# A change to a kernel

A Trainium2 kernel in raw Bass. Each change is traced through the code before it is run; then its result is given, and at the end why.

## The inputs

From the reference program:

~~~python
D_MODEL = 1024
BATCH = 1
SEQ = 1024
DEPTH = 1
DEC_BATCH = 8
DEC_SEQ = 4
PAST_LEN = 2048
PAGE_SIZE = 128
ATT_HEADS = 8
ATT_HEAD_DIM = 64
KV_HEADS = 2
ATT_GROUP = ATT_HEADS // KV_HEADS
ATT_WIDTH = ATT_HEADS * ATT_HEAD_DIM
ROPE_THETA = 500000.0
ATT_ROPE_DIMS = ATT_HEAD_DIM // 4
IDX_HEADS = 8
IDX_DIM = 64
IDX_ROPE_DIMS = IDX_DIM // 4
TOPK_MAX = 256
Q_BLOCK = 128
RET_HEADS = 4
RET_HEAD_DIM = 128
RET_WIDTH = RET_HEADS * RET_HEAD_DIM
RET_ROPE_THETA = 10000.0
RET_CHUNK = 128
MIX_WIDTH = ATT_WIDTH + RET_WIDTH
PEER_HEADS = 8
PEER_NKEYS = 128
PEER_EXPERTS = PEER_NKEYS * PEER_NKEYS
PEER_KEY_DIM = 128
PEER_HALF = PEER_KEY_DIM // 2
PEER_TOPK = 16
PEER_BLOCK = 128
NORM_EPS = 1e-6
GN_EPS = 1e-6
IN_SPLITS = (ATT_WIDTH, KV_HEADS * ATT_HEAD_DIM, KV_HEADS * ATT_HEAD_DIM,
             IDX_HEADS * IDX_DIM, IDX_DIM, IDX_HEADS,
             RET_WIDTH, RET_WIDTH, RET_WIDTH, RET_WIDTH)
IN_WIDTH = sum(IN_SPLITS)
F32 = jnp.float32
def setup_inputs(seed: int = 0) -> dict:
    key = jax.random.key(seed)
    ks = jax.random.split(key, 20)
    n_pages = PAST_LEN // PAGE_SIZE
    n_used = DEC_BATCH * n_pages
    n_phys = n_used + (n_used + 3) // 4
    perm = jax.random.permutation(ks[0], n_phys)[:n_used]
    page_table = perm.reshape(DEC_BATCH, n_pages).astype(jnp.int32)
    nrm = jax.random.normal
    return {
        'x_prompt': nrm(ks[1], (BATCH, SEQ, D_MODEL), F32),
        'x_sample': nrm(ks[2], (DEC_BATCH, DEC_SEQ, D_MODEL), F32),
        'cache_k': nrm(ks[3], (DEPTH, n_phys, PAGE_SIZE, KV_HEADS, ATT_HEAD_DIM), F32),
        'cache_v': nrm(ks[4], (DEPTH, n_phys, PAGE_SIZE, KV_HEADS, ATT_HEAD_DIM), F32),
        'cache_idx_k': nrm(ks[5], (DEPTH, n_phys, PAGE_SIZE, IDX_DIM), F32),
        'state_ret': nrm(ks[6], (DEPTH, DEC_BATCH, RET_HEADS, RET_HEAD_DIM, RET_HEAD_DIM), F32),
        'page_table': page_table,
        'norm_attn_w': 1.0 + 0.02 * nrm(ks[7], (DEPTH, D_MODEL), F32),
        'w_in': nrm(ks[8], (DEPTH, D_MODEL, IN_WIDTH), F32) * D_MODEL ** -0.5,
        'ret_gn_w': 1.0 + 0.02 * nrm(ks[9], (DEPTH, RET_WIDTH), F32),
        'w_out': nrm(ks[10], (DEPTH, MIX_WIDTH, D_MODEL), F32) * MIX_WIDTH ** -0.5,
        'norm_ffn_w': 1.0 + 0.02 * nrm(ks[11], (DEPTH, D_MODEL), F32),
        'peer_w_q': nrm(ks[12], (DEPTH, D_MODEL, PEER_HEADS * PEER_KEY_DIM), F32) * D_MODEL ** -0.5,
        'peer_sub_keys_1': nrm(ks[13], (DEPTH, PEER_NKEYS, PEER_HALF), F32) * PEER_HALF ** -0.5,
        'peer_sub_keys_2': nrm(ks[14], (DEPTH, PEER_NKEYS, PEER_HALF), F32) * PEER_HALF ** -0.5,
        'peer_u': nrm(ks[15], (DEPTH, PEER_EXPERTS, D_MODEL), F32) * D_MODEL ** -0.5,
        'peer_v': nrm(ks[16], (DEPTH, PEER_EXPERTS, D_MODEL), F32) * PEER_HEADS ** -0.5,
        'final_norm_w': 1.0 + 0.02 * nrm(ks[17], (D_MODEL,), F32),
    }
def setup_inputs(seed=0):
    import zlib
    import numpy as np
    out = dict(_drawn_inputs(seed))
    spreads = {}
    factors = {'ret_gn_w': 8.938, 'final_norm_w': 23.421, 'norm_ffn_w': 10.518, 'cache_k': 2.831}
    for name, (base, spread) in spreads.items():
        noise = np.random.default_rng([zlib.crc32(name.encode()), seed]).standard_normal(out[name].shape)
        drawn = base * np.exp(spread * noise) if base else spread * noise
        out[name] = jnp.asarray(drawn.astype(out[name].dtype))
    for name, factor in factors.items():
        out[name] = (out[name] * factor).astype(out[name].dtype)
    return out
~~~

## The kernel

This version passes the check below. Parts that the changes do not touch are left out, as marked.

~~~python
from contextlib import ExitStack
import numpy as np
import concourse.bass as bass
from concourse import mybir
F32 = mybir.dt.float32
I32 = mybir.dt.int32
U32 = mybir.dt.uint32
BF16 = mybir.dt.bfloat16
ALU = mybir.AluOpType
ACT = mybir.ActivationFunctionType
AX = mybir.AxisListType
P = 128
D = 1024
KC = D // P
# ... lines 15 to 19 left out
TILES = SEQ // P
SAMPLE = TILES
# ... lines 22 to 26 left out
PASS = {t: p for p, tiles in enumerate(PASSES) for t in tiles}
EARLY = 2
EARLY_TILES = [t for tiles in PASSES[:EARLY] for t in tiles]
WBUF = 6
HA, HD, KVH = 8, 64, 2
HI = 8
HR, RD = 4, 128
# ... lines 34 to 40 stand in the diff
PH, PK, NKEY, EXPERTS = 8, 16, 128, 128 * 128
SLOTS = PH * PK
CAND = PK + (PK - 1) * PK // 2
RING = 8
# ... lines 45 to 52 left out
SL = PAST + NS
LOGG = [float(np.log1p(-(2.0 ** (-5.0 - h)))) for h in range(HR)]
def constants():
# ... lines 56 to 63 left out
    def decay(n, same):
# ... lines 65 to 71 left out
        qd = np.broadcast_to(np.exp(lg[:, None] * (within[None, :] + 1))[None], (P, HR, n))
# ... lines 73 to 99 left out
    s128[:, 128:384] = np.broadcast_to(np.eye(NB)[:, :, None], (NB, NB, NT)).reshape(1, -1)
# ... lines 101 to 105 left out
def claims(what, t, part):
# ... lines 107 to 140 left out
    elif what == "slogits":
# ... lines 142 to 149 left out
    elif what == "nT":
        names += [("nT", t, h) for h in range(2 if t < TILES else 1)]
# ... lines 152 to 179 left out
def psum_plan(schedule):
    names = [name for what, t, part in schedule for name in claims(what, t, part)]
    return {name: (k % 4, k // 4) for k, name in enumerate(names)}
def long_plan(schedule):
    front, back = [], []
    for what, t, part in schedule:
# ... lines 186 to 197 left out
    plan = {name: (4, k) for k, name in enumerate(front)}
    plan.update({name: (5, k) for k, name in enumerate(back)})
    return plan
TURNED = ("qiT", "qaT", "qrT", "krT")
class Step:
    def __init__(self, what, t, part, on="", cost=0.0, after=0, lag=1.2):
        self.entry = (what, t, part)
        self.on, self.cost, self.after, self.lag = on, cost, after, lag
def front_steps(t):
    w = (t + 1) / TILES
    if t < TILES:
        nch = (t + 4) // 4
        steps = [Step("load", t, 0, "", 0, 1, 8.0)]
        steps += [Step("turn", t, i, "P", 0.8, 1 if i == 0 else 0) for i in range(4)]
        if t >= 2:
            order = [(c, h) for c in range(nch) for h in range(HI)]
            for k, part in enumerate(order):
                steps.append(Step("score", t, part, "P", 0.9, 1 if k == 0 else 0))
                if k:
                    steps.append(Step("scored", t, order[k - 1], "D", 0.75, 3 if k > 1 else 2, 0.3))
            steps.append(Step("scored", t, order[-1], "D", 0.75, 2, 0.3))
        steps += [Step("decay", t, 0, "P", 1.2), Step("decayed", t, 0, "D", 2.3, 1, 0.3), Step("hold", t, 0, "P", 2.4, 1, 0.5),
# ... lines 220 to 226 stand in the diff
        for h in range(HA + 3):
            cost = (1.8 * w if h < HA else 0) + (1.5 * w if 2 <= h < HA + 2 else 0) + (2.4 * w if h >= 3 else 0)
            if 1 <= h <= HA:
                steps.append(Step("soften", t, h - 1, "D", 0.4 + 1.4 * w, 1, 0.8 + w))
            steps.append(Step("attend", t, h, "P", cost, 0 if h < 2 else 3 if h <= HA else 1, 0.4 + 1.2 * w))
        steps += [Step("mixed", t, 0, "D", 1.0, 1, 0.3)]
    else:
        steps = [Step("load", t, 0, "", 0, 1, 12.0), Step("sheads", t, 0, "P", 3.0, 1, 2.5), Step("spad", t, 0, "D", 4.0, 2, 0.3),
                 Step("sdecay", t, 0, "P", 1.2, 2), Step("sdecayed", t, 0, "D", 4.5, 1, 0.3), Step("sret", t, 0, "P", 10.0, 1, 0.5)]
# ... lines 236 to 240 left out
        steps += [Step("sstored", t, 0, "D", 0.2, 0, 0.3)]
        steps += [Step("retained", t, 0, "D", 2.3), Step("retained", t, 1, "D", 2.2), Step("retained", t, 2, "D", 2.6)]
        steps += [Step("sturn", t, 0, "P", 2.3), Step("sspread", t, 0, "D", 2.6, 1, 0.3), Step("swi", t, 0, "P", 2.8, 1, 0.4),
                  Step("swiT", t, 0, "D", 1.6, 1, 12.0)]
# ... lines 245 to 253 stand in the diff
                steps += [Step("slogits", t, (b, c), "P", 2.0, 1, 1.2) for b in range(4, 8) for c in range(6)]
            for c in range(6):
                if c < 5:
                    steps += [Step("smask", t, (g, c), "P", 1.0, 0 if c else 1, 0.4)]
# ... lines 258 to 264 left out
def back_steps(t):
    n = heads_of(t)
    steps = [Step("resid", t, 0, "", 0, 0, 4.0)]
    for j in range(CHUNKS):
# ... lines 269 to 271 left out
        if j % 4 == 3:
            steps.append(Step("add", t, j // 4, "D", 0.8, 1, 4.0 if j == 3 else 0.3))
    steps += [Step("norm", t, k, "D", (4.4, 1.6, 1.6)[k], 0, 0.3) for k in range(3)]
    steps += [Step("pack", t, 0, "", 0, 1, 0.0), Step("nT", t, 0, "P", 3.0, 1, 1.8)]
# ... lines 276 to 283 left out
def project_steps(p):
    tiles = PASSES[p]
    steps = [Step("fetch", tiles[0], p, "", 0, 1, 9.0)] if p >= EARLY else []
    for t in tiles[len(tiles) * (p < EARLY):]:
        steps.append(Step("rows", t, 0, "P", 2.6, len(steps), 1.8))
        steps.append(Step("scale", t, 0, "D", 5.0, len(steps), 0.3))
# ... lines 290 to 303 left out
class Stream:
    def __init__(self, steps, begins, length):
        self.steps, self.at, self.ends = steps, 0, [0.0]
        work = [e.cost + 0.3 for e in steps]
        total = sum(work)
# ... lines 309 to 312 left out
    def head(self):
        return self.steps[self.at] if self.at < len(self.steps) else None
    def ready(self):
        e = self.head()
        back = max(self.at + 1 - e.after, 0) if e.after else 0
        return self.ends[min(back, self.at)] if e.after else 0.0
    def advance(self, end):
        self.ends.append(max(self.ends[-1], end))
        self.at += 1
# ... lines 322 to 324 left out
def make_schedule():
    s = [(what, t, 0) for t in PASSES[0] for what in ("rows", "scale")]
    for n in range(PIECES):
# ... lines 328 to 334 left out
        if n + 2 in EARLY_TILES:
            s += [("rows", n + 2, 0), ("scale", n + 2, 0)]
# ... lines 337 to 340 left out
    for t, (begins, ends) in enumerate(FRONT_DUE):
# ... lines 342 to 348 left out
    chosen, keyed, mixed, seeded, finished, kept = {}, {}, {}, {}, {}, {}
# ... lines 350 to 352 left out
    def arrival(t, k):
# ... lines 354 to 356 left out
        free = max(chosen[t], projected[0]) + LATENCY
# ... lines 358 to 372 left out
    def candidates():
        for kind, stream in heads():
# ... lines 375 to 387 left out
            if what == "nT" and len(kept) > len(finished):
                continue
            if what == "resid":
                if t not in mixed or (t and t - 1 not in seeded) or (t >= 2 and t - 2 not in finished):
                    continue
                ready = max(ready, mixed[t], seeded.get(t - 1, 0.0))
            yield e.on, ready, stream.due[stream.at], kind
        t, k = dot
        if t in chosen and projected:
            at = arrival(t, k)
            if at is not None:
                yield "D", at, t * PERIOD + PERIOD * k / units(0), "unit"
        t, k = pair
        if t in chosen and t not in seeded:
            yield "P", kept.get(t - 1, 0.0), -1e9, "seed"
# ... lines 403 to 409 stand in the diff
                yield "D", kept[t], (t + 1.15) * PERIOD, "finish"
            elif not blocked(("frow", t, 0)):
                yield "P", scaled[t] - 2.0, -1e8, "frow"
    while len(finished) <= TILES:
# ... lines 414 to 424 left out
        if kind in ("front", "back", "project"):
# ... lines 426 to 429 left out
            listed.add(e.entry)
# ... lines 431 to 437 left out
            turned[0] += what == "nT"
# ... lines 439 to 445 left out
            elif stream.head() is None:
                chosen[t] = end
# ... lines 448 to 461 left out
        elif kind == "seed":
            s.append(("seed", pair[0], 0))
            clock["P"] = seeded[pair[0]] = start + 1.8
        elif kind == "sums":
# ... lines 466 to 471 left out
            if k + 1 == units(t):
                s.append(("ycopy", t, 0))
                kept[t] = clock["P"] + 1.8
                pair = (t + 1, 0)
        else:
            t = len(finished)
            s.append(("finish", t, int(t in scaled)))
            listed.add(s[-1])
# ... lines 480 to 484 left out
def build(nc, x_p, x_s, cache_k, cache_v, cache_ik, state_in, pages, w_in, w_out, w_q, sk, uv,
          cols, c_rope, c_main, c_dec, c_s32, c_s128, c_fold,
          y_p, y_s, k_p, v_p, ik_p, st_p, k_s, v_s, ik_s, st_s):
    schedule = make_schedule()
    short, long = psum_plan(schedule), long_plan(schedule)
    kept_no = {e[1:]: k for k, e in enumerate(e for e in schedule if e[0] == "keep")}
    kept_by = [max(k for e, k in kept_no.items() if PASS[e[0]] == p) + 1 for p in range(len(PASSES))]
    pieces = [e[1:] for e in schedule if e[0] == "piece" and e[1]]
    piece_no = {e: k for k, e in enumerate(pieces)}
    turned_at = {e: k for k, e in enumerate(e for e in pieces if e[1] < ROTATED)}
    stores = [0] * HCS
    stored_by, passed = [], {}
    for k, (t, n) in enumerate(pieces):
        stores[k % HCS] += 1 + 2 * (n == 2) + (n == 5)
        stored_by.append(stores[k % HCS])
        passed[PASS[t]] = list(stores)
    rope_by = [16 * (1 + max(tiles[-1] + 1 - len(EARLY_TILES), 0)) for tiles in PASSES]
    score_no = {n[1:]: k for k, n in enumerate(n for n in short if n[0] == "score")}
    turned_no = {n[1:]: k for k, n in enumerate(n for n in short if n[0] == "pT")}
    def column(t, s):
        return HALF * (s % 2) + s // 2 if t < TILES else s
    def rows(t):
        return P if t < TILES else NS
    def x_of(t):
        return x_p[t * P:(t + 1) * P, :] if t < TILES else x_s
    with ExitStack() as ctx:
        def sb(name, shape, dt=F32):
            return ctx.enter_context(nc.sbuf_tensor(name, shape, dt))
# ... lines 513 to 516 left out
        weights = sb("weights", [P, 128 * 256])
        main = sb("main", [P, 344])
        dec = sb("dec", [P, 1024])
        keysT = sb("keysT", [P, 256])
        state = sb("state", [P, HR, RD])
        kv = sb("kv", [P, 2048 + SL])
        Hb = sb("Hb", [P, INW])
        spare = sb("spare", [P, 2048 + SL])
        mid = sb("mid", [P, 2, 512])
        ahead = sb("ahead", [P, 2, D])
        h1 = sb("h1", [P, D])
        xp = sb("xp", [P, 2, 2, D])
        eid = sb("eid", [P, 2, SLOTS], I32)
        gate = sb("gate", [P, 2, PH, PK])
        diag = sb("diag", [P, 4, HALF])
        rt = sb("rt", [P, 2, P])
        colw = sb("colw", [P, 28])
        tiny = sb("tiny", [P, 64])
        nmx = sb("nmx", [P, 8])
# ... lines 536 to 542 stand in the diff
        coef = sb("coef", [P, 8])
        xa = [weights[:, 12288 + 1024 * i:12288 + 1024 * (i + 1)] for i in range(2)]
        wch = [weights[:, 16384 + 2048 * i:16384 + 2048 * (i + 1)] for i in range(3)]
        chunked = "p (k n) -> p k n"
# ... lines 547 to 549 left out
        for tiles in PASSES[EARLY:]:
            for k, t in enumerate(tiles):
                xa.append(Hb[:, 1024 * k:1024 * (k + 1)])
                xT.append(spare[:, 1024 * k:1024 * k + KC * rows(t)].rearrange(chunked, k=KC))
                rot.append(spare[:, 2304 + 144 * k:2304 + 144 * (k + 1)])
        first_hc = [weights[:, 31248 + 256 * i:31248 + 256 * (i + 1)] for i in range(HCS)]
        later_hc = [spare[:, 2736 + 256 * i:2736 + 256 * (i + 1)] for i in range(HCS)]
# ... lines 557 to 567 left out
        nT = weights[:, 11264:12288].rearrange("p (k n) -> p k n", k=KC)
# ... lines 569 to 580 left out
        iota16 = main[:, 128:144]
# ... lines 582 to 591 left out
        gathered_v = [G, spare[:, 2048:4096]]
        scs = kv[0:NS, 2048:2048 + SL]
        qaT = spare[:, 0:1024].rearrange("p (h n) -> p h n", h=HA)
        qiT = spare[:, 2048:3072].rearrange("p (h n) -> p h n", h=HI)
        qrT, krT = (spare[:, 512 * k:512 * (k + 1)].rearrange("p (g n) -> p g n", g=4) for k in (2, 3))
        S = spare[:, 2048:2048 + SL]
        so = spare[:, 0:256].rearrange("p (g n) -> p g n", g=2)
# ... lines 599 to 602 left out
        knew = sb("knew", [P, 2, NS])
        pt = sb("pt", [P, NB], I32)
        ptf = sb("ptf", [P, NB])
        gi = sb("gi", [P, NB], I32)
        qiS = spare[:, 0:512].rearrange("p (a b h t) -> p a b h t", a=2, b=NB, h=HA)
        qaS = spare[:, 512:768].rearrange("p (b h t) -> p b h t", b=NB, h=HA)
        qrS = spare[:, 512:640].rearrange("p (h n) -> p h n", h=HR)
        krS = spare[:, 640:768].rearrange("p (h n) -> p h n", h=HR)
        wi_new = spare[:, 768:832]
        wi_past = spare[:, 1024:2048].rearrange("p (b q n) -> p b q n", b=NB, q=P // NS)
        positive = [kv[:, 2048:2560], kv[:, 2560:3072], kv[:, 3072:3136]]
# ... lines 614 to 621 stand in the diff
        full = [sem(f"full{i}") for i in range(6)]
        free = [sem(f"free{i}") for i in range(6)]
        def where(name):
            return short[name] if name in short else long[name]
# ... lines 626 to 665 left out
        cut_ready = sem("cut_ready")
        counted = sem("counted")
# ... lines 668 to 675 left out
        chosen = sem("chosen")
        wout_in = [sem(f"wout_in{i}") for i in range(4)]
        out_used = sem("out_used")
        y_kept = sem("y_kept")
        packed = sem("packed")
        seeded = sem("seeded")
# ... lines 682 to 687 left out
        y_out = sem("y_out")
        sconsts_in = sem("sconsts_in")
        stored = sem("stored")
        dve_chain = sem("dve_chain")
# ... lines 692 to 713 left out
        def _(sp):
# ... lines 715 to 756 left out
            for what, t, part in schedule:
# ... lines 758 to 848 left out
                elif what == "resid":
                    if t:
                        sp.wait_ge(seeded, t)
# ... lines 852 to 860 left out
                elif what == "pick" and part == 7 and t < TILES:
                    sp.wait_ge(chosen, t + 1)
# ... lines 863 to 873 left out
                elif what == "finish" and part:
                    copied(sp, ("wfin", t, 1))
                    sp.dma_start(y_p[t * P:t * P + R, :] if t < TILES else y_s, ykeep[0:R, :]).then_inc(y_out, 16)
            sp.wait_ge(y_out, 16 * (TILES + 1))
# ... lines 878 to 880 left out
        def _(pe):
# ... lines 882 to 892 left out
            def piece(t, n):
# ... lines 894 to 901 left out
                else:
                    rhs = []
                    for h in (2 * n, 2 * n + 1):
                        src, done, count = half_buffer(p, h)
                        pe.wait_ge(done, count)
# ... lines 907 to 1074 left out
            def seed(t, part):
# ... lines 1076 to 1082 left out
                mm.then_inc(seeded, 1)
# ... lines 1084 to 1183 left out
            def slogits(t, part):
# ... lines 1185 to 1206 left out
            def smask(t, part):
                g, c = part
                pe.wait_ge(mask_ready, SAMPLE + 1)
# ... lines 1210 to 1249 left out
        def _(dve):
            V = nc.vector
            count = [0]
            def link(ins):
                count[0] += 1
                ins.then_inc(dve_chain, 1)
                dve.wait_ge(dve_chain, count[0])
            def tt(o, a, b, op):
                link(V.tensor_tensor(o, a, b, op))
            def inverse_root(dst, src, R, w):
                y, a = tiny[0:R, 58:58 + w], tinyb[0:R, 0:w]
                link(V.tensor_scalar(y.bitcast(I32), src.bitcast(I32), -0.5, float(0x5F3759DF), ALU.mult, ALU.add))
                for k in range(3):
# ... lines 1263 to 1265 left out
                    if k < 2:
                        tt(y, y, a, ALU.mult)
                return V.tensor_tensor(dst, y, a, ALU.mult)
            def inverse_rms(dst, src, R):
# ... lines 1270 to 1273 left out
                link(V.scalar_tensor_tensor(tiny[0:R, 22:23], tiny[0:R, 20:21], tiny[0:R, 20:21], tiny[0:R, 21:22], ALU.mult, ALU.add))
                link(V.tensor_scalar(tiny[0:R, 22:23], tiny[0:R, 22:23], EPS, None, ALU.add))
# ... lines 1276 to 1282 left out
            def rotate(h, c0, n, hd, half, cos, sin, R):
                x = h[0:R, c0:c0 + n * hd].rearrange("p (n d) -> p n d", n=n)
                x1, x2 = x[:, :, 0:half], x[:, :, half:2 * half]
                cb = cos[0:R, None, :].broadcast_to((R, n, half))
                sb_ = sin[0:R, None, :].broadcast_to((R, n, half))
# ... lines 1288 to 1293 left out
                return V.tensor_tensor(x2, x2, s1, ALU.add)
            def turn_piece(h, c, t, n):
# ... lines 1296 to 1304 left out
                if n == 5:
# ... lines 1306 to 1308 left out
                    return V.tensor_copy(twice.rearrange("p (a d) -> p a d", a=2), h[0:R, None, c:c + HD].broadcast_to((R, 2, HD)))
# ... lines 1310 to 1332 left out
            def retained(t, part):
# ... lines 1334 to 1336 left out
                if part == 0:
# ... lines 1338 to 1340 left out
                    link(V.tensor_scalar(tiny[0:R, 32:36], ms[:, :, 1], EPS, None, ALU.add))
# ... lines 1342 to 1357 left out
            def decayed(t, part):
# ... lines 1359 to 1366 left out
                V.tensor_tensor(kr, kr, main[:, 272:276, None].broadcast_to((P, HR, RD)), ALU.mult).then_inc(kd_ready, 1)
            def carried(t, part):
                b = filled(dve, ("state", t))
                for h in range(HR):
                    ins = V.scalar_tensor_tensor(state[:, h, :], state[:, h, :], float(np.exp(LOGG[h] * P)),
                                                 b[:, h * RD:(h + 1) * RD], ALU.mult, ALU.add)
# ... lines 1373 to 1377 left out
            def scored(t, part):
# ... lines 1379 to 1386 left out
                else:
                    V.scalar_tensor_tensor(d, mid[:, m % 2, 0:w], wi, d, ALU.mult, ALU.add).then_inc(relu_used, 1)
                dve.wait_ge(relu_used, m + 1)
                if c == t // 4 and h == HI - 1:
                    tt(sc[:, t * P:(t + 1) * P], sc[:, t * P:(t + 1) * P], causal, ALU.add)
            def topk(t, part):
# ... lines 1393 to 1428 stand in the diff
                        link(V.memset(sc[:, 0:t * P], 0.0))
                    V.tensor_scalar(sc[:, t * P:(t + 1) * P], causal, -1.0, -BIG, ALU.is_lt, ALU.mult).then_inc(mask_ready, 1)
# ... lines 1431 to 1443 stand in the diff
                        link(V.tensor_tensor(limit, limit, step, ALU.max))
                        link(V.tensor_scalar(compared(t), a, limit, 0.0, ALU.is_ge, ALU.add, accum_out=count))
                        link(V.tensor_scalar(step, count, float(TOPK), CHOSEN, ALU.is_lt, ALU.mult))
                        link(V.scalar_tensor_tensor(limit, limit, step, low, ALU.add, ALU.max))
                        return
                    if part == 1:
                        link(V.tensor_scalar(compared(t), a, limit, 0.0, ALU.is_gt, ALU.add, accum_out=count))
                        link(V.tensor_scalar(count, count, -1.0, float(TOPK), ALU.mult, ALU.add))
                        return
                    c = w * (part - 2) if t == SAMPLE else 0
                    x = a[:, c:c + w]
                    if t == SAMPLE or part == 2:
                        link(V.tensor_scalar(tied, x, limit, None, ALU.is_equal))
                        if c:
                            link(V.tensor_copy(step, ties[:, w - 1:w]))
                        link(V.tensor_tensor_scan(ties, tied, tied, step if c else 0.0, ALU.add, ALU.max))
                    if t == SAMPLE or part == 3:
                        link(V.scalar_tensor_tensor(tied, ties, count, tied, ALU.is_gt, ALU.mult))
                        link(V.scalar_tensor_tensor(tied, x, limit, tied, ALU.is_lt, ALU.max))
                        ins = V.tensor_scalar(x, tied, -BIG, None, ALU.mult)
                    if part < (5 if t == SAMPLE else 3):
                        if t == SAMPLE:
# ... lines 1466 to 1469 left out
            def soften(t, h):
# ... lines 1471 to 1473 left out
                for c in range(nch):
                    w = min(512, (t + 1) * P - 512 * c)
                    b = filled(dve, ("logit", t, h, c))
                    ins = V.tensor_tensor_reduce(S[:, 1024 * (h % 2) + 512 * c:1024 * (h % 2) + 512 * c + w], b[:, 0:w],
                                                 sc[:, 512 * c:512 * c + w], 1.0, -3.0e38, ALU.add, ALU.max,
# ... lines 1479 to 1486 left out
            def mixed(t, part):
# ... lines 1488 to 1491 left out
                release(V.tensor_tensor(dst, o[:, :].rearrange("p (h d) -> p h d", h=HA),
                                        tiny[:, 50:58, None].broadcast_to((P, HA, HD)), ALU.mult), ("att", t))
                released(dve, ("att", t))
                V.memset(tiny[0:1, 36:37], 0.0).then_inc(mix_ready, 1)
            def add(t, n):
# ... lines 1497 to 1499 left out
                release(V.tensor_tensor(h1[0:R, 512 * n:512 * (n + 1)], b[0:R, :], h1[0:R, 512 * n:512 * (n + 1)], ALU.add), ("out", t, n))
# ... lines 1501 to 1516 left out
            def top16(groups):
                last = [0] * len(groups)
                for step in range(5):
                    for k, (vals, idxs, a) in enumerate(groups):
                        if step:
                            dve.wait_ge(dve_chain, last[k])
                        half = slice(0, 8) if step < 3 else slice(8, 16)
                        if step in (0, 3):
                            ins = V.max(vals[:, half], a)
                        elif step == 2:
# ... lines 1527 to 1530 left out
                        count[0] += 1
                        last[k] = count[0]
                dve.wait_ge(dve_chain, count[0])
# ... lines 1534 to 1536 left out
            def cand(t, part):
# ... lines 1538 to 1542 left out
                V.tensor_tensor(c3[:, :, 0:PK], v4[:, :, 0, 0:1].broadcast_to((P, nh, PK)), v4[:, :, 1, :], ALU.add)
                tt(c4, v4[:, :, 0, 1:PK, None].broadcast_to((P, nh, PK - 1, PK // 2)),
                   v4[:, :, 1, None, 0:PK // 2].broadcast_to((P, nh, PK - 1, PK // 2)), ALU.add)
            def best(t, i):
                nh = heads_of(t)
                top16([(sv[:, h, :], si[:, h, :], keys_sb[:, CAND * h:CAND * (h + 1)]) for h in (2 * i, 2 * i + 1)])
                if i == nh // 2 - 1:
                    V.tensor_tensor(gate[:, t % 2, 0:nh], sv[:, 0:nh], sv[:, 0:nh, 0:1].broadcast_to((P, nh, PK)),
                                    ALU.subtract).then_inc(gate_shifted, 1)
            def pick_experts(t, i):
                nh = heads_of(t)
                n = nh * PK
                if i == 0:
# ... lines 1556 to 1560 left out
                    link(V.tensor_scalar(abf[:, 0, 0:n], abf[:, 0, 0:n], -1.0, 0.0, ALU.add, ALU.max))
                    tt(abf[:, 1, 0:n], abf[:, 1, 0:n], pick[:, 0, 0:n], ALU.add)
                elif i < 7:
# ... lines 1564 to 1567 left out
                    if stage == 0:
                        tt(eq, abf[:, a, 0:n, None].broadcast_to((P, n, PK)), iota16[:, None, :].broadcast_to((P, n, PK)), ALU.is_equal)
# ... lines 1570 to 1573 left out
                else:
# ... lines 1575 to 1581 left out
                    V.tensor_tensor(g, g, total[:, :, None].broadcast_to((P, nh, PK)), ALU.mult).then_inc(chosen, 1)
                    dve.wait_ge(chosen, t + 1)
# ... lines 1584 to 1666 left out
            def smasked(t, part):
# ... lines 1668 to 1673 left out
                ins = V.tensor_tensor_reduce(d, d, b[:, 0:w], 1.0, -3.0e38, ALU.add, ALU.max, tiny[:, 40 + c:41 + c])
# ... lines 1675 to 1688 left out
            steps = {"scale": scale_rows, "piece": first_piece, "rotate": rotate_piece, "decayed": decayed, "carried": carried, "retained": retained, "scored": scored, "topk": topk,
                     "mask": mask, "soften": soften, "mixed": mixed, "add": add, "norm": norm, "top": top, "cand": cand, "best": best,
# ... lines 1691 to 1693 left out
            for what, t, part in schedule:
# ... lines 1695 to 1697 left out
        def _(act):
            A = nc.scalar
            def turned_rows(t, part):
                R = rows(t)
                if t == 0:
                    act.wait_ge(consts_in, 32)
                    A.activation(tinya[0:1, 0:4], main[0:1, 0:4], ACT.Copy).then_inc(act_chain, 1)
                    act.wait_ge(act_chain, 1)
                for g in range(2):
                    b = filled(act, ("xT", t, g))
                    for k in range(4):
                        ins = A.activation(xT[t][:, 4 * g + k, 0:R], b[:, k * R:(k + 1) * R], ACT.Copy, scale=colw[:, 4 * g + k:4 * g + k + 1])
                    release(ins, ("xT", t, g))
            def piece(t, n):
# ... lines 1712 to 1725 left out
                release(A.activation(dst, b[0:R, 0:w], ACT.Copy, scale=rx[0:R, t:t + 1]), ("proj", t, n))
            def keep_keys(t, n):
                R = rows(t)
                b = filled(act, ("keysT", t, n))
                if t == SAMPLE:
# ... lines 1731 to 1733 left out
                release(A.activation(dst, b[:, 0:R], ACT.Copy), ("keysT", t, n))
                released(act, ("keysT", t, n))
                A.activation(tinya[0:1, 0:1], tinya[0:1, 1:2], ACT.Copy).then_inc(keys_kept, 1)
            def turn(t, part):
# ... lines 1738 to 1741 left out
                if part < 2:
                    dst = (qiT, qaT)[part]
                    src = b[:, :].rearrange("p (g n) -> p g n", g=4)
                    A.activation(dst[:, 0:8:2, :], src, ACT.Copy, scale=main[:, 277:278])
                    release(A.activation(dst[:, 1:8:2, :], src, ACT.Copy, scale=main[:, 278:279]), (name, t))
                else:
                    dst = (qrT, krT)[part - 2]
                    release(A.activation(dst[:].rearrange("p g n -> p (g n)"), b[:, :], ACT.Copy), (name, t))
            def silu(t, part):
# ... lines 1751 to 1758 left out
                A.activation(Hb[0:R, KR:KR + 512], Hb[0:R, GR:GR + 512], ACT.Silu).then_inc(silu_ready, 1)
            def score(t, part):
# ... lines 1761 to 1766 left out
                release(A.activation(mid[:, m % 2, 0:w], b[:, 0:w], ACT.Relu), ("score", t, c, h))
            def attend(t, step):
                nch = (t + 4) // 4
                if 2 <= step < HA + 2:
                    g = step - 2
                    for c in range(nch):
# ... lines 1773 to 1777 left out
                        release(A.activation(mid[:, m % 2, 0:n * P], b[:, 0:n * P], ACT.Copy), ("pT", t, g, c))
            def soften(t, h):
# ... lines 1780 to 1782 left out
                A.activation(s_h, s_h, ACT.Exp, bias=nmx[:, h:h + 1], scale=HD ** -0.5, accum_out=rs[:, h:h + 1]).then_inc(probs_ready, 1)
            def keep(t, name, dst, g):
# ... lines 1785 to 1787 left out
                release(A.activation(dst[:, 4 * g:4 * g + 4, 0:R], src, ACT.Copy), (name, t, g))
            def turn_mix(t, part):
                R = rows(t)
                keep(t, "mixT", mixT, 0)
                b = filled(act, ("mixT", t, 1))
                for k in range(4):
                    ins = A.activation(mixT[:, 4 + k, 0:R], b[:, k * R:(k + 1) * R], ACT.Copy, scale=colw[:, 8 + k:9 + k])
                release(ins, ("mixT", t, 1))
            def turn_norm(t, part):
                if t >= 2:
                    act.wait_ge(y_out, 16 * (t - 1))
                n = min(rows(t), HALF)
                for h in range(rows(t) // n):
                    b = filled(act, ("nT", t, h))
                    src = b[:, 0:KC * n].rearrange("p (k n) -> p k n", k=KC)
                    release(A.activation(nT[:, :, n * h:n * (h + 1)], src, ACT.Copy), ("nT", t, h))
            def peer_queries(t, i):
                if i % 2:
                    keep(t, "peerq", mixT, i // 2)
            def match_keys(t, n):
                if t:
                    act.wait_ge(chosen, t)
                b = filled(act, ("keys", t, n))
                release(A.activation(keys_sb[:, 512 * n:512 * (n + 1)], b[:, :], ACT.Copy), ("keys", t, n))
            def gate_exps(t, part):
                act.wait_ge(gate_shifted, t + 1)
                g = gate[:, t % 2, 0:heads_of(t)]
                A.activation(g, g, ACT.Exp).then_inc(gate_exp, 1)
            def unit(t, k):
# ... lines 1817 to 1822 left out
                A.activation(gl[:, c:c + PAIR], hv[:, c:c + PAIR], ACT.Gelu).then_inc(gelu_ready, 1)
                act.wait_ge(gelu_ready, n0 // PAIR + 1)
                for s in range(PAIR):
                    g = column(t, PAIR * k + s)
                    ins = A.activation(coef[:, c + s:c + s + 1], gl[:, c + s:c + s + 1], ACT.Copy, scale=gates[:, g:g + 1])
                ins.then_inc(coef_ready, 1)
                act.wait_ge(coef_ready, n0 // PAIR + 1)
                for n in range(n0, n0 + PAIR):
                    if n >= 4:
                        act.wait_ge(row_used, n - 3)
                    A.activation(diag[:, n % 4, 0:W], select[:, 0:W], ACT.Copy, scale=coef[:, n % RING:n % RING + 1]).then_inc(diag_ready, 1)
            def ycopy(t, part):
                R = rows(t)
                act.wait_ge(row_used, SLOTS * t + PAIR * units(t))
                if t:
                    act.wait_ge(y_out, 16 * t)
                A.activation(ykeep[0:R, 0:512], yacc[0:R, 0:512], ACT.Copy)
                A.activation(ykeep[0:R, 512:1024], yacc[0:R, 512:1024], ACT.Copy).then_inc(y_kept, 1)
            def count_above(t, part):
                if part < CUTS:
# ... lines 1843 to 1853 stand in the diff
                    src = b[:, NS * pair:NS * (pair + 4)].rearrange("p (h b t) -> p h b t", h=4, b=NB)
                    ins = A.activation(qiS[:, a, :, first:HI:2, :].rearrange("p b h t -> p h b t"), src, ACT.Copy,
                                       scale=main[:, 277 + a:278 + a])
                release(ins, ("qiT", t))
                for name, dst in (("qrT", spare[:, 512:640]), ("krT", spare[:, 640:768])):
                    b = filled(act, (name, t))
                    release(A.activation(dst, b[:, 0:128], ACT.Copy), (name, t))
            def sturn(t, part):
                b = filled(act, ("qaT", t))
                release(A.activation(qaS.rearrange("p b h t -> p h b t"), b[:, 0:256].rearrange("p (h b t) -> p h b t", h=HI, b=NB), ACT.Copy), ("qaT", t))
            def sscores(t, b_):
                if b_ < NB:
                    for half in range(2):
                        b = filled(act, ("skT", b_, half))
                        release(A.activation(mid[:, half, :], b[:, :], ACT.Copy), ("skT", b_, half))
                    b = filled(act, ("sdot", b_))
                    release(A.activation(positive[b_ % 2], b[:, :], ACT.Relu), ("sdot", b_))
                    return
                b = filled(act, ("ssum", t))
                release(A.activation(mid[:, 0, :], b[:, :], ACT.Copy), ("ssum", t))
                b = filled(act, ("snew", t))
                release(A.activation(positive[2], b[:, 0:2 * NS], ACT.Relu), ("snew", t))
            def slogits(t, part):
# ... lines 1877 to 1879 left out
                if c < 4:
                    b = filled(act, ("sKT", b_, c))
                    release(A.activation(mid[:, c % 2, :], b[:, :], ACT.Copy), ("sKT", b_, c))
                if c:
# ... lines 1884 to 1886 left out
                    release(A.activation(S[p0:p0 + 32, 512 * (c - 1):512 * (c - 1) + w], b[p0:p0 + 32, 0:w], ACT.Copy), ("slog", b_, c - 1))
            def sexp(t, g):
                act.wait_ge(smax_ready, g + 1)
                A.activation(S[:, 0:SL], S[:, 0:SL], ACT.Exp, bias=nmx[:, g:g + 1], scale=HD ** -0.5, accum_out=rs[:, g:g + 1]).then_inc(sexp_ready, 1)
            def sprobs(t, part):
# ... lines 1892 to 1894 left out
                if c < 4:
                    ins = A.activation(pTs[:, 4 * c:4 * c + 4, :], b[:, :].rearrange("p (k n) -> p k n", k=4), ACT.Copy)
                else:
                    ins = A.activation(knewp, b[0:NS, 0:P], ACT.Copy)
                release(ins, ("spT", g, c))
            steps = {"rows": turned_rows, "piece": piece, "keep": keep_keys, "turn": turn, "retained": silu, "score": score, "attend": attend, "soften": soften, "mixT": turn_mix,
                     "nT": turn_norm, "peerq": peer_queries, "keys": match_keys, "gexp": gate_exps, "unit": unit, "topk": count_above,
                     "ycopy": ycopy, "sheads": sheads, "sturn": sturn, "sscores": sscores, "slogits": slogits, "sexp": sexp,
                     "sprobs": sprobs}
            for what, t, part in schedule:
# ... lines 1905 to 1907 left out
        def _(pool):
# ... lines 1909 to 1913 left out
            def unit(t, k):
                if k == 0:
# ... lines 1916 to 1921 left out
                    pool.wait_ge(chosen, t + 1)
# ... lines 1923 to 1951 left out
            def slogits(t, part):
# ... lines 1953 to 1975 left out
            steps = {"unit": unit, "swi": swi, "sscores": sscores, "slogits": slogits, "svalue": svalue, "sout": sout}
            for what, t, part in schedule:
# ... lines 1978 to 2027 left out
~~~

## The check

Each version is built for the chip and then run in the instruction-level simulator with its race detector on. The run must end, and the outputs must be finite and agree with the reference within bounds. A version can fail by a data race, a semaphore race, a deadlock, NaN or inf, wrong values, a read of memory that it has not written, or a refusal by the build. The simulator fills memory that was never written with NaN and refuses most reads of bytes that still belong to an earlier tile.

## Change 1, to the kernel above

~~~diff
--- before.py
+++ after.py
@@ -34,7 +34,7 @@
 QA, KA, VA, QI, KI, WI, QR, KR, VR, GR = 0, 512, 640, 768, 1280, 1344, 1352, 1864, 2376, 2888
 INW = 3400
 TOPK = 256
-CUTS = 16
+CUTS = 32
 TINIEST = 1.1754944e-38
 ULP = 0.75 * 2.0 ** -23
 PARTS = 8
@@ -220,7 +220,7 @@
                   Step("carry", t, 0, "P", 1.2, 0, 0.5), Step("carried", t, 0, "D", 1.4, 1, 0.3),
                   Step("retained", t, 0, "D", 2.3), Step("retained", t, 1, "D", 2.2), Step("retained", t, 2, "D", 2.6)]
         if t >= 2:
-            steps += [Step("topk", t, k, "D", 0.8, 1 if k else 0, 1.8 + 2.3 * w) for k in range(CUTS + 1)]
+            steps += [Step("topk", t, k, "D", 0.5, 1 if k else 0, 0.9 + 0.8 * w) for k in range(CUTS + 1)]
             steps += [Step("mask", t, k, "D", (1.5, 0.3, 0.1, 0.1)[k] + (1.1, 1.1, 1.7, 3.0)[k] * w, 0, 0.3) for k in range(4)]
         else:
             steps += [Step("mask", t, 0, "D", 0.6, 0, 0.3)]
@@ -245,9 +245,9 @@
         steps += [Step("sscores", t, b, "P", 6.5, 1, 2.0 if b < NB else 1.2) for b in range(NB + 1)]
         steps += [Step("splace", t, 0, "D", 9.0, 1, 0.3)]
         for k in range(CUTS + 1):
-            steps += [Step("topk", t, k, "D", 0.8, (3 if k > 2 else 1) if k else 0, 6.0)]
-            if 1 <= k <= 12:
-                steps += [Step("slogits", t, ((k - 1) // 3, 2 * ((k - 1) % 3) + j), "P", 2.0, 3) for j in range(2)]
+            steps += [Step("topk", t, k, "D", 0.5, (3 if 2 <= k % 8 <= 7 else 2) if k else 0, 2.5)]
+            if k < CUTS and k % 8 in (1, 2, 3, 4, 5, 6):
+                steps += [Step("slogits", t, (k // 8, k % 8 - 1), "P", 2.0, 2)]
         steps += [Step("mask", t, k, "D", 3.5 if k != 1 else 2.6, 0, 0.3) for k in range(6)]
         for g in range(2):
             if g:
@@ -403,7 +403,7 @@
         if t in seeded and (t, k) in weighed and (k + 1 < units(t) or turned[0] == turned[1]):
             yield "P", weighed[t, k] + 1.0, t * PERIOD + PERIOD * k / units(0), "sums"
         t = len(finished)
-        if t in kept and (t + 1 in seeded or t == TILES):
+        if t in kept and (t + 1 in seeded or t + 1 not in chosen):
             if t in rowed:
                 yield "D", rowed[t], -1e8, "finish"
             elif t not in scaled:
@@ -536,7 +536,7 @@
         rs = sb("rs", [P, 8])
         rx = sb("rx", [P, TILES + 1])
         tinya = sb("tinya", [P, 4])
-        cut = sb("cut", [P, 20])
+        cut = sb("cut", [P, 10])
         tinyb = sb("tinyb", [P, 4])
         hv = sb("hv", [P, 8])
         gl = sb("gl", [P, 8])
@@ -614,8 +614,8 @@
         knewp = spare[0:NS, 896:1024]
         qdm = spare[:, 1024:2048].rearrange("p (b h n) -> p b h n", b=NB, h=HR)
         qpad = S[0:NS, 0:1024].rearrange("p (h c d) -> p h c d", h=HA, c=KVH)
-        def compared(t, k=0):
-            return (spare[:, 1024 + 512 * k:1536 + 512 * k].bitcast(BF16)[:, 0:(t + 1) * P] if t < TILES else
+        def compared(t):
+            return (spare[:, 1024:1536].bitcast(BF16)[:, 0:(t + 1) * P] if t < TILES else
                     spare[0:NS, 768:1808].bitcast(BF16))
         psum = [ctx.enter_context(nc.psum_tensor(f"bank{i}", [P, 512], F32)) for i in range(6)]
         yacc = ctx.enter_context(nc.psum_tensor("yacc", [P, 1024], F32))
@@ -1393,36 +1393,28 @@
                 a = sc[:, 0:(t + 1) * P] if t < TILES else scs
                 R = rows(t)
                 N = (t + 1) * P if t < TILES else SL
-                most = float(N + 1 - 2 * TOPK)
-                counts, trial, scales = cut[0:R, 0:3], cut[0:R, 3:6], cut[0:R, 6:9]
-                sign, least, digit = cut[0:R, 9:10], cut[0:R, 10:11], cut[0:R, 12:13].bitcast(I32)
-                base = cut[0:R, 11:12].bitcast(I32)
-                ladder = cut[0:R, 17:20].bitcast(I32)
+                count, flag, at = cut[0:R, 0:1], cut[0:R, 1:2].bitcast(I32), cut[0:R, 2:3].bitcast(I32)
+                sign, least = cut[0:R, 3:4], cut[0:R, 4:5]
                 if part == 0:
-                    if t == 2:
-                        link(V.tensor_copy(cut[:, 17:20].bitcast(I32), iota16[:, 1:4]))
                     if t == SAMPLE:
                         tt(scs[:, PAST:SL], scs[:, PAST:SL], s32[:, 396:428], ALU.add)
-                    link(V.memset(scales[:, 0:2], -1.0))
-                    link(V.memset(scales[:, 2:3], 1.0))
-                    link(V.memset(trial[:, 0:1], 0.0))
-                    V.memset(trial[:, 1:3], 2.0).then_inc(cut_ready, 1)
+                    link(V.memset(cut[0:R, 2:3], 0.0))
+                    V.memset(sign, 1.0).then_inc(cut_ready, 1)
                     return
-                dve.wait_ge(counted, 3 * (CUTS * (t - 2) + part))
+                dve.wait_ge(counted, CUTS * (t - 2) + part)
                 if part == 1:
-                    link(V.tensor_scalar(sign, counts[:, 0:1], most, 2.0, ALU.is_gt, ALU.mult))
-                    link(V.tensor_scalar(counts[:, 1:2], counts[:, 1:2], most, 2.0, ALU.is_le, ALU.mult))
-                    link(V.tensor_scalar(counts[:, 2:3], counts[:, 2:3], -most, 2.0, ALU.is_le, ALU.mult))
-                    tt(cut[0:R, 11:12], counts[:, 1:2], counts[:, 2:3], ALU.add)
+                    link(V.tensor_scalar(sign, count, float(2 * TOPK - 1 - N), 2.0, ALU.is_ge, ALU.mult))
                     link(V.tensor_scalar(sign, sign, -1.0, None, ALU.add))
-                    link(V.tensor_scalar(least, sign, -most, None, ALU.mult))
+                    link(V.tensor_scalar(least, sign, float(2 * TOPK - 1 - N), None, ALU.mult))
+                    V.memset(cut[0:R, 2:3], -2.0).then_inc(cut_ready, 1)
+                    return
+                bit = CUTS - part
+                link(V.tensor_scalar(flag, count, least, float(2 ** bit), ALU.is_lt, ALU.mult))
+                ins = V.scalar_tensor_tensor(at, flag, 2 ** bit // 2, at, ALU.bitwise_xor, ALU.bitwise_xor)
+                if bit:
+                    ins.then_inc(cut_ready, 1)
                 else:
-                    link(V.tensor_scalar(scales, counts, least, 0.0, ALU.is_le, ALU.add, accum_out=cut[0:R, 13:14]))
-                    link(V.tensor_scalar(digit, cut[0:R, 13:14], float(4 ** (CUTS - part)), None, ALU.mult))
-                    tt(base, base, digit, ALU.bitwise_xor)
-                if part < CUTS:
-                    V.scalar_tensor_tensor(trial.bitcast(I32), ladder, 2 * (CUTS - part - 1), base.broadcast_to((R, 3)),
-                                           ALU.logical_shift_left, ALU.bitwise_xor).then_inc(cut_ready, 1)
+                    link(ins)
             def mask(t, part):
                 if t < 2:
                     if t:
@@ -1431,13 +1423,13 @@
                 else:
                     R = rows(t)
                     a = sc[:, 0:(t + 1) * P] if t < TILES else scs
-                    low, sign = cut[0:R, 11:12], cut[0:R, 9:10]
-                    limit, count, step = cut[0:R, 14:15], cut[0:R, 15:16], cut[0:R, 16:17]
+                    low, sign = cut[0:R, 2:3], cut[0:R, 3:4]
+                    limit, count, step = cut[0:R, 6:7], cut[0:R, 7:8], cut[0:R, 8:9]
                     N = (t + 1) * P if t < TILES else SL
                     w = N if t < TILES else SL // 4
                     tied, ties = (S[:, 0:N], S[:, 1024:1024 + N]) if t < TILES else (spare[0:NS, 768:768 + w], spare[0:NS, 1288:1288 + w])
                     if part == 0:
-                        link(V.scalar_tensor_tensor(limit, low, TINIEST, low, ALU.is_ge, ALU.mult))
+                        link(V.scalar_tensor_tensor(limit, low, -TINIEST, low, ALU.is_le, ALU.mult))
                         link(V.tensor_scalar(limit, limit, sign, -1.0, ALU.mult, ALU.mult))
                         link(V.scalar_tensor_tensor(step, limit, ULP, limit, ALU.mult, ALU.add))
                         link(V.tensor_tensor(low, limit, step, ALU.min))
@@ -1843,11 +1835,7 @@
                     R = rows(t)
                     a = sc[:, 0:(t + 1) * P] if t < TILES else scs
                     act.wait_ge(cut_ready, CUTS * (t - 2) + part + 1)
-                    for k in range(3):
-                        scale = cut[0:R, 9:10] if part else cut[0:R, 6 + k:7 + k]
-                        if t == SAMPLE and k:
-                            act.wait_ge(counted, CUTS * (t - 2) * 3 + 3 * part + k)
-                        A.activation(compared(t, k), a, ACT.Sign, bias=cut[0:R, 3 + k:4 + k], scale=scale, accum_out=cut[0:R, k:k + 1]).then_inc(counted, 1)
+                    A.activation(compared(t), a, ACT.Sign, bias=cut[0:R, 2:3], scale=cut[0:R, 3:4], accum_out=cut[0:R, 0:1]).then_inc(counted, 1)
             def sheads(t, part):
                 b = filled(act, ("qiT", t))
                 for a, first, pair in ((0, 0, 0), (0, 1, 5), (1, 1, 0), (1, 0, 4)):
~~~

### Trace

1. Hunks, in order.
   - `CUTS` goes from 16 to 32.
   - `front_steps`: new cost and lag on the `topk` steps.
   - Sample steps: new `after` values, and one `slogits` step per eligible `topk` instead of two.
   - `candidates`: the `finish` condition becomes `t + 1 in seeded or t + 1 not in chosen`.
   - `cut` shrinks from 20 to 10 columns.
   - `compared` loses `k` and uses only `spare[:, 1024:1536]`, or `spare[0:NS, 768:1808]` for the sample tile.
   - `topk` on Vector becomes a binary search; it touches `cut`, `counted`, `cut_ready` and `dve_chain`.
   - `mask` moves its columns and flips the sign of `low`.
   - `count_above` on Scalar makes one count per part instead of three and loses an inner `counted` wait.

2. `cut_ready` arithmetic. Vector increments it once in part 0, once in part 1, and in each later part with `bit = CUTS - part` nonzero, which is parts 2 to 31. That is 1 + 1 + 30 = 32 per tile. Scalar waits for `CUTS * (t - 2) + part + 1`: at t=2 for 1 to 32, at t=5 for 97 to 128, at t=8 for 193 to 224. The totals match.

3. `counted` arithmetic. Scalar acts while `part < CUTS`, so parts 0 to 31 give 32 increments. Vector waits for `CUTS * (t - 2) + part`, part 1 to 32: at t=2 that is 1 to 32, at t=8 it is 193 to 224. Part 32 waits for the last count, and nothing is left over for the next tile.

4. Can these two waits close a cycle? Vector part k needs Scalar part k-1, an earlier entry. Scalar part k needs Vector part k, the same entry. Each engine's loop is `for what, t, part in schedule`, so these dependencies always point backwards.

5. Races on `cut`. In part 0, `link(V.memset(cut[0:R, 2:3], 0.0))` completes before the `sign` memset whose increment releases Scalar. In part 1, three linked writes to `sign` and `least` precede the memset of -2.0 that increments `cut_ready`. In part k, `flag` is linked before the `at` update, and that update's increment releases Scalar. Vector's next read of `at` is behind `counted`, which is behind that increment. Scalar rewrites `cut[0:R, 0:1]` only after `cut_ready`, so after Vector's linked read of the count. Part 32 uses `link(ins)`, so `mask` sees the final `at`.

6. The lost wait `act.wait_ge(counted, ...)` separated three sample writes into one buffer within a part. With one write per part, consecutive writes are separated by Vector's wait on `counted` and Scalar's wait on `cut_ready`. `mask` writes `compared(t)` after part 32's wait, through links, and the next tile's Scalar write follows a later Vector increment.

7. Does the search find the right value? At zero, the count is positives minus negatives. `count >= 2 * TOPK - 1 - N` gives sign +1, so the 256th largest is nonnegative; otherwise sign is -1. For t=2, N=384 and the bound is 127. With T equal to the 256th value and no ties, 255 lie above and 128 below: 127, so equality keeps it. For sign -1, `least` is -127; at the 256th value the reversed count is 128 - 255 = -127, also kept. Both directions seek the largest T that meets the bound.

8. Bits. -2.0 is 0xC0000000: the sign bit and bit 30. Part 2 has bit 30; `flag` is 2^30 when the trial is too large, and `at = flag ^ 2^29 ^ at` clears bit 30 if needed and sets bit 29. Part 17 has bit 15 and sets bit 14. Part 32 has bit 0: `2 ** 0 // 2` is 0, so bit 0 is only kept or cleared. `at` finishes as -T. Can the trial reach a NaN pattern? Only if all exponent bits were kept, which needs a 256th score near 2^127. Rows from t=2 on have at least 257 causal keys, so the mask constant is not the threshold.

9. Is the immediate legal and raw? The old code passed an integer shift amount to `logical_shift_left` in the same instruction form. The Trainium skill's page on DVE scalar operands says bit-vector mode takes an immediate as a raw 32-bit pattern and is exact for XOR. `flag` is a power of two, so its fp32 to int32 conversion is exact.

10. `mask`. `low` is -T, and `(low <= -TINIEST) * low` zeroes a subnormal. `limit = limit * sign * -1` gives T for sign +1 and -T for sign -1, as step 7 requires. The old low was positive with the sign defined the other way, so the unchanged multiply stays right. Columns 6, 7, 8 are distinct from 2 and 3 and fit in 10.

11. `compared`. At t=7, 1024 bf16 elements fill 512 words, 1024 to 1536; the sample's 2080 fill 1040 words, 768 to 1808. `S` starts at 2048, so interleaved `slogits` writes do not meet it, and `qaS` ends at 768. The new extents are subsets of the old.

12. Sample `slogits`. k%8 from 1 to 6 with k below 32 yields (0,0) to (3,5), 24 parts in the old order: k=1 gives (0,0), k=17 gives (2,0), k=30 gives (3,5). `after` 3 looks one step too far back with only one `slogits` between counts: for k=2 it reads the end of part 0. Does that break order? `Stream.at` still advances down the list, so only the time estimate is optimistic, and the semaphores hold the data.

13. `finish`. For t=8, 9 is never in `chosen`, so the old `t == TILES` case survives. For earlier tiles, finish may now precede the next choice. The old condition could have stuck: `nT` is refused while `len(kept) > len(finished)`, and the next seed needs a choice, which comes after `nT`. The new clause opens that. `ycopy` waits for `y_out` of earlier tiles, and an earlier finish only helps it. The bodies of `finish` and `frow` are left out, so any hidden dependence on the next seed cannot be traced.

14. Weighing. Counts, bits, signs and space close. The riskiest new access is the in-place XOR of `at` that Scalar reads as bias; `dve.wait_ge(counted, CUTS * (t - 2) + part)` closes it against the previous read. The remaining doubt is the reshaped schedule meeting left-out code. The forecast is a pass; wrong values or a hang from the reordered finish would be the less likely outcomes.

Verdict before the run: it passes the check (chance of passing: 77 in 100).

### Result

The version failed with a data race.

~~~text
RaceCondition: Single-core race (core 0)
WRITE(weights) without proper synchronization with prior op READ(weights) which is DVE instruction #5636, but this WRITE is only synchronized with DVE instructions through #5635.
Prior Instruction I-18412 : DVE BNStats wait:S[y_kept]>=8 out=[dt.float32@tiny_set+8:[[64, 128], [1, 6]]] in=[dt.float32@weights_set+11264:[[32768, 128], [1, 512]]]  update:S[dve_chain]++1
Current Instruction I-26142 : ACT Activation wait:S[full2]>=179 out=[dt.float32@weights_set+11264:[[32768, 128], [128, 8], [1, 32]]] in=[dt.float32@bank2_set:[[512, 128], [1, 256]], 0, 1, 0] func=ActivationFunctionType.Copy  update:S[free2]++1
~~~

## Trying a fix

The read is Vector's `BNStats`, waiting for `y_kept` 8, thus likely the first half of `finish` of tile 7. The write, eight runs of 32 columns at `weights` 11264, is `turn_norm` storing `nT` of tile 8. Its wait, `16 * (t - 1)`, is 112: tiles 0 to 6 stored. The old `candidates` condition put `seed` of tile 8, hence its `nT`, before that `finish`. The new `t + 1 not in chosen` lets `finish` of tile 7 go first, and `len(kept) > len(finished)` then holds `nT` back until it is listed. That orders the list, not the engines. The wait must count the finishes listed ahead of `nT`. A fixed `16 * t` would deadlock where `nT` precedes `ycopy`; restoring the condition would undo the scheduler's way out.

~~~diff
--- before.py
+++ after.py
@@ -1787,6 +1787,7 @@
                 release(ins, ("mixT", t, 1))
             def turn_norm(t, part):
-                if t >= 2:
-                    act.wait_ge(y_out, 16 * (t - 1))
+                done = sum(e[0] == "finish" and e[2] for e in schedule[:schedule.index(("nT", t, part))])
+                if done:
+                    act.wait_ge(y_out, 16 * done)
                 n = min(rows(t), HALF)
                 for h in range(rows(t) // n):
~~~

Each counted `finish` with part 1 ends in one store adding 16 to `y_out`, after Vector's reads of the buffer, so both those reads and the store's read precede `nT`. For tile 8 the wait becomes 128. Only entries listed earlier are awaited, so no cycle should arise. Where `finish` follows `nT`, the count stays at `t - 1`. The schedule is unchanged. The remaining risk is left-out scratch shared by `finish` and the next tile's steps, or another fault behind this one. Chance of passing: 82 in 100.

The patched version passed the check.

The run confirms that counting the finished stores listed before each `nT` closes the reported order; the patched version was not run on a chip. The patch cures the fault and adds no more order than the shared bytes need, since every counted store reads them. The body of `finish` and the line that places `ykeep` are left out; that the stores read the columns of `nT` is taken from the reported `BNStats`, which waits for `y_kept` and reads `weights` at 11264. It keeps the new `finish` condition and gives up only the copy's freedom to start before those stores end. No other printed line shows the same slip.

## Why change 1 failed

The deciding rule is that a buffer's readers must be ordered before the next write of its bytes; it comes from the code and the message. Before the change two scheduler tests made the constant exact: `resid` required `t - 2` in `finished`, and `finish` required the next tile's seed. So `nT` always stood behind exactly `t - 1` finished tiles.

A chip is exposed too: the Trainium skill's overview says engines synchronize only through semaphores and calls unsynchronized access a real hazard.

The trace in hindsight. Step 13 stopped short. Its "an earlier finish only helps it" is true of `ycopy`, but it looked only at `ycopy`'s wait, never at `turn_norm`'s `y_out` wait with its constant `16 * (t - 1)`. It had the key fact in hand, that the new clause lets finish precede the next choice, but did not ask which waits were counted for the old order. That `turn_norm` waits for output stores before writing `nT` was the hint that the two share bytes.

Its "The old condition could have stuck" holds, but it stops before the consequence: under the old condition, that same refusal meant that no schedule with `ycopy(t)` before `nT(t + 1)` could end, and the fixed count relied on it.

Step 14's "Counts, bits, signs and space close" had never counted `y_out`, and its forecast of a pass was wrong. It named the `at` XOR as the riskiest access, while the reordered finish was mentioned only as a vague chance of wrong values or a hang.

The counts for `cut_ready` and `counted` in steps 2 and 3 stand on recounting.

To carry over. When a change relaxes a scheduler condition, recount each fixed semaphore threshold that relied on the old order, including waits in functions the diff does not touch, for every tile that the new order can reach.
